# Gated recurrent and convolution mixer, routed mixture of experts, layer norms

A Trainium2 kernel in raw Bass, and a series of changes to it. Each change is traced through the code, then its result is given.

One hand-synchronised program runs on five queues. The sync and scalar queues load inputs and weights, the tensor engine projects `x` and mixes it, and the scalar and vector engines evaluate gates, convolutions and layer norms, with the Pool engine supplying constants and reciprocal square roots. The expert phase runs in blocks of 32 routed rows: the tensor engine multiplies gathered rows by gate-up weights from the two-slot `gu_buf`, and the activations by down weights from `dn_buf`. It then accumulates the results into PSUM banks 0 to 3, while the vector loop prepares `onehot`, `gated` and the activations for each block. Semaphores counted per block, such as `gu_used`, `rows_ps` and `back_ps`, order the engines, and the block counts in `bounds` tell the sync queue when a weight slot may be refilled.

## The inputs

The reference program's inputs, by name, type and shape:

~~~text
x: float32 [1, 256, 1024]
w_in: float32 [1, 1024, 2560]
conv_w: float32 [1, 3, 512]
lru_conv_w: float32 [1, 4, 512]
lru_conv_b: float32 [1, 512]
w_rgate: float32 [1, 8, 64, 64]
b_rgate: float32 [1, 512]
w_igate: float32 [1, 8, 64, 64]
b_igate: float32 [1, 512]
lru_lambda: float32 [1, 512]
w_out: float32 [1, 1024, 1024]
ln1_g: float32 [1, 1024]
ln1_b: float32 [1, 1024]
w_router: float32 [1, 1024, 32]
b_router: float32 [1, 32]
w_gate_up: float32 [1, 32, 1024, 2048]
b_gate_up: float32 [1, 32, 2048]
w_down: float32 [1, 32, 1024, 1024]
b_down: float32 [1, 32, 1024]
ln2_g: float32 [1, 1024]
ln2_b: float32 [1, 1024]
~~~

## The kernel

This version passes the check below. Parts that the changes do not touch are left out, as marked.

~~~python
from contextlib import ExitStack
import concourse.bass as bass
from concourse import mybir
F32 = mybir.dt.float32
BF16 = mybir.dt.bfloat16
I32 = mybir.dt.int32
U32 = mybir.dt.uint32
ALU = mybir.AluOpType
ACT = mybir.ActivationFunctionType
AX = mybir.AxisListType
P = 128
SLOTS = 32
GROUPS = P // SLOTS
LRU_C = 8.0
SWIGLU_LIMIT = 7.0
SWIGLU_ALPHA = 1.702
LN_EPS = 1e-5
TOP_K = 4
GELU_IN = 2.0 * (2.0 / 3.141592653589793) ** 0.5
GELU_CUBE = 0.044715
TINY = 1e-35
def trunk(nc, x, w_in, conv_w, lru_conv_w, lru_conv_b, w_rgate, b_rgate, w_igate, b_igate, lru_lambda, w_out,
          ln1_g, ln1_b, w_router, b_router, w_gate_up, b_gate_up, w_down, b_down, ln2_g, ln2_b, out):
    SEQ, D = x.shape[1], x.shape[2]
    KT = D // P
    TH = SEQ // P
    C = D // 2
    CT = C // P
    E = w_router.shape[2]
    F = w_down.shape[2]
    HD = w_rgate.shape[2]
    CW = conv_w.shape[1]
    LW = lru_conv_w.shape[1]
    alpha = (2.0 * x.shape[0]) ** 0.25
    assert (SEQ, D, E, F) == (256, 1024, 32, 1024) and 2 * HD == P
    QF = F // GROUPS
    MAXB = TOP_K * SEQ // SLOTS + E
    GC = 4
    DC = 2
    GK = KT // GC
    PIECE = 512
    RX, RG, CC, CH, CB = range(5)
    COLS = {RX: 3 * C, RG: 3 * C + C, CC: C, CH: 2 * C, CB: 0}
    with ExitStack() as ctx:
        def sb(name, shape, dt=F32):
            return ctx.enter_context(nc.sbuf_tensor(name, shape, dt))
        def sem(name):
            return ctx.enter_context(nc.semaphore(name))
# ... lines 49 to 83 left out
        def take(n):
            at[0] += n
            return scratch[:, at[0] - n:at[0]]
# ... lines 87 to 102 left out
        dn_extra = [late[:, 0, :], late[:, 1, :], mix_v[:, D:2 * D], turned_v[:, D:2 * D]]
        ident_v = ident[:].rearrange("p (j e) -> p j e", j=GROUPS)
        sel_bf = bias_sel[:].rearrange("p j s -> p (j s)")[:, 0:E].bitcast(BF16).rearrange("p (h e) -> p h e", h=TH)
        prm = small[:, 0:64]
        N_PRM = CT * (LW + CW + 4)
        off_lw, off_cw, off_lb, off_br, off_bi, off_lam = [CT * v for v in (0, LW, LW + CW, LW + CW + 1, LW + CW + 2, LW + CW + 3)]
        ps = ctx.enter_context(nc.psum_tensor("ps", [P, 8, 512], F32))
        HB, Y0, Y1, TB = 4, 5, 6, 7
        RB, YB = Y0, Y1
        def half(bank, n):
            return ps[:, bank, 256 * n:256 * n + 256]
        def mixed(h, c):
            return ps[:, 2 * h + c, :]
        def summed(h, c):
            return ps[:, 2 * c:2 * c + 2, QF * h:QF * (h + 1)]
        def like(v, tile):
            return tile.rearrange("p (a n) -> p a n", a=2) if len(v.shape) == 3 else tile
        S = {n: sem(n) for n in (
            "x_in0", "x_in1", "params_in", "matrices_in", "router_in", "wout_in0", "wout_in1", "ln1_in", "ln2_in", "bgu_in", "bdn_in", "extra_in", "stored",
            "ident_ok", "consts", "params_zero", "matrices_zero", "closed_zero",
            "params_ps", "params_ok", "xt_ps", "xt_act", "xt_dve", "proj", "rx_sb", "rg_sb", "cc_sb", "u_ok", "lam_ok", "lam_sig",
            "softplus_ok", "gates_ps", "gate_sb", "tanh_ok", "tanh_kept", "sqrt_ok", "gelu_in", "gelu_sig", "ch_used",
            "mix_lru", "mix_conv", "lru_out_ps", "out_ps",
            "var_ok", "centred", "rstd_ok", "x1_ok", "x1t_ps", "x1t_act", "x1t_dve", "lpart_ps", "lpart_sb", "logits_ps", "exp_in", "exp_ok",
            "gates_ok", "gates_t_ps", "gates_t_ok", "sel_ok", "rank_ps", "closed_ok", "closed_ps", "bounds_ok",
            "onehot0", "rows0_ps",
            "rows_t_ok", "sel_bias", "h_ps", "onehot_ok", "y_sb", "back_sb", "rows_ps", "gated_ok", "back_ps", "act_ok",
            "act_t_sb", "y_ps", "glu_ok", "lin_ok", "scaled_ok", "sig_ok",
            "acc_done", "fin_var", "fin_centred", "fin_rstd", "fin_ok", "dve_link", "pool_link")}
        w_in_s = [sem(f"w_in{i}") for i in range(5)]
        rx2_in = sem("rx2_in")
        gu_in = [[sem(f"gu_in{b}{c}") for c in range(GC)] for b in range(2)]
        dn_in = [sem(f"dn_in{c}") for c in range(DC)]
        gu_used = [sem(f"gu_used{c}") for c in range(GC - 1)] + [S["h_ps"]]
        dn_used = [sem("dn_used0"), S["y_ps"]]
        gu_src = w_gate_up[0].rearrange("e (p k) n -> e p (k n)", p=P)
        dn_src = w_down[0].rearrange("e (p q) n -> e p (q n)", p=P)
        DK = KT // DC
        GRUN, DRUN = GK * 2 * F, DK * D
        def gu_chunk(b, c):
            return gu_buf[:, b, GK * c:GK * (c + 1), :].rearrange("p k n -> p (k n)")
        def dn_chunk(c):
            return dn_buf[:, DK * c:DK * (c + 1), :].rearrange("p q n -> p (q n)")
        w_in_src = w_in[0].rearrange("(k p) n -> p k n", p=P)
        w_out_src = w_out[0].rearrange("(k p) n -> p k n", p=P)
        x_src = x[0].rearrange("(h p) d -> p h d", p=P)
        out_dst = out[0].rearrange("(h p) d -> p h d", p=P)
        block = ctx.enter_context(nc.Block())
        @block.sync
        def _(sp):
            def load_gu(e, b, c):
                return sp.dma_start(gu_chunk(b, c), gu_src[e][:, GRUN * c:GRUN * (c + 1)]).then_inc(gu_in[b][c], 16)
            def load_dn(e, c):
                return sp.dma_start(dn_chunk(c), dn_src[e][:, DRUN * c:DRUN * (c + 1)]).then_inc(dn_in[c], 16)
            for h in range(TH):
                sp.dma_start(xs[:, h, :], x_src[:, h, :]).then_inc(S[f"x_in{h}"], 16)
            sp.wait_ge(S["params_zero"], 1)
            row = 0
            for src, n in ((lru_conv_w[0].rearrange("k (i p) -> (k i) p", p=P), LW), (conv_w[0].rearrange("k (i p) -> (k i) p", p=P), CW),
                           (lru_conv_b[0].rearrange("(i p) -> i p", p=P), 1), (b_rgate[0].rearrange("(i p) -> i p", p=P), 1),
                           (b_igate[0].rearrange("(i p) -> i p", p=P), 1), (lru_lambda[0].rearrange("(i p) -> i p", p=P), 1)):
                sp.dma_start(params_in[row:row + n * CT, :], src).then_inc(S["params_in"], 16)
                row += n * CT
            half_p = PIECE // 2
            sp.dma_start(w_piece[:, piece_slot[RX], :, 0:half_p], w_in_src[:, :, COLS[RX]:COLS[RX] + half_p]).then_inc(w_in_s[RX], 16)
            sp.dma_start(w_piece[:, piece_slot[RX], :, half_p:], w_in_src[:, :, COLS[RX] + half_p:COLS[RX] + PIECE]).then_inc(rx2_in, 16)
            for i in (RG, CC, CH):
                sp.dma_start(w_piece[:, piece_slot[i]], w_in_src[:, :, COLS[i]:COLS[i] + PIECE]).then_inc(w_in_s[i], 16)
            sp.wait_ge(S["proj"], 1)
            sp.dma_start(w_piece[:, piece_slot[CB]], w_in_src[:, :, COLS[CB]:COLS[CB] + PIECE]).then_inc(w_in_s[CB], 16)
            for c in range(2):
                load_gu(0, 0, c)
            sp.wait_ge(S["proj"], 2)
            sp.dma_start(w_out_v[:, 0:CT], w_out_src[:, CT:KT]).then_inc(S["wout_in0"], 16)
            for c in range(2, GC):
                load_gu(0, 0, c)
            sp.wait_ge(S["gates_ps"], 2)
            sp.dma_start(late[:, 0, :], ln1_g[0:1, :].to_broadcast([P, D])).then_inc(S["ln1_in"], 16)
            sp.dma_start(late[:, 1, :], ln1_b[0:1, :].to_broadcast([P, D])).then_inc(S["ln1_in"], 16)
            sp.wait_ge(S["proj"], 3)
            sp.dma_start(w_out_v[:, CT:KT], w_out_src[:, 0:CT]).then_inc(S["wout_in1"], 16)
            sp.wait_ge(S["proj"], 4)
            load_gu(1, 1, 3)
            sp.wait_ge(S["proj"], 5)
            load_gu(1, 1, 0)
            bias_src = b_gate_up[0].rearrange("e (two j n) -> j e two n", two=2, j=GROUPS)
            for j in range(GROUPS):
                sp.dma_start(b_gu[E * j:E * (j + 1), :].rearrange("p (two n) -> p two n", two=2), bias_src[j]).then_inc(S["bgu_in"], 16)
            def load_extra(j):
                sp.dma_start(dn_extra[j], dn_src[1][:, D * j:D * (j + 1)]).then_inc(S["extra_in"], 16)
# ... lines 193 to 199 left out
            sp.wait_ge(S["out_ps"], 2 * TH)
            load_gu(1, 1, 2)
            sp.wait_ge(S["x1_ok"], 2 * TH)
            load_extra(0)
            load_extra(1)
            sp.wait_ge(S["lpart_ps"], 1)
            load_extra(2)
            for j in range(GROUPS):
                sp.dma_start(b_dn[E * j:E * (j + 1), :], b_down[0][:, QF * j:QF * (j + 1)]).then_inc(S["bdn_in"], 16)
            sp.wait_ge(S["bounds_ok"], 1)
            def blocks_before(e):
                return sp.value_load(bounds[0:1, bass.ds(e, 1)], min_val=1, max_val=MAXB)
            def stream_gu(e, b):
                used = blocks_before(e - 1)
                for c in range(GC):
                    sp.wait_ge(gu_used[c], used)
                    sp.dma_start(gu_chunk(b, c),
                                 gu_src[bass.ds(e, 1)].rearrange("o p r -> p (o r)")[:, GRUN * c:GRUN * (c + 1)]).then_inc(gu_in[b][c], 16)
            def stream_dn_chunk(e, c, used):
                sp.wait_ge(dn_used[c], used)
                sp.dma_start(dn_chunk(c), dn_src[bass.ds(e, 1)].rearrange("o p r -> p (o r)")[:, DRUN * c:DRUN * (c + 1)]).then_inc(dn_in[c], 16)
            def stream_dn(e):
                used = blocks_before(e)
                for c in range(DC):
                    stream_dn_chunk(e, c, used)
            stream_gu(2, 0)
            after_0 = blocks_before(1)
            stream_dn_chunk(1, 1, after_0)
            stream_dn_chunk(2, 0, after_0)
            stream_dn_chunk(2, 1, blocks_before(2))
            stream_gu(3, 1)
            with sp.Fori(2, E // 2) as pair:
                stream_dn(pair * 2 - 1)
                stream_gu(pair * 2, 0)
                stream_dn(pair * 2)
                stream_gu(pair * 2 + 1, 1)
            stream_dn(E - 1)
            sp.dma_start(late[:, 0, :], ln2_g[0:1, :].to_broadcast([P, D])).then_inc(S["ln2_in"], 16)
            sp.dma_start(late[:, 1, :], ln2_b[0:1, :].to_broadcast([P, D])).then_inc(S["ln2_in"], 16)
            for h in range(TH):
                for c in range(2):
                    sp.wait_ge(S["fin_ok"], 2 * h + c + 1)
                    sp.dma_start(out_dst[:, h, 512 * c:512 * c + 512], xs[:, h, 512 * c:512 * c + 512]).then_inc(S["stored"], 16)
            sp.wait_ge(S["stored"], 16 * 2 * TH)
        @block.gpsimd
        def _(pool):
            links = [0]
            def link(ins):
                links[0] += 1
                ins.then_inc(S["pool_link"], 1)
                pool.wait_ge(S["pool_link"], links[0])
            nc.gpsimd.memset(params_in, 0.0).then_inc(S["params_zero"], 1)
            link(nc.gpsimd.memset(ident[:], 0.0))
            nc.gpsimd.affine_select(out=ident[:], in_=ident[:], compare_op=ALU.not_equal, fill=1.0, base=0,
                                    pattern=[[-1, P]], channel_multiplier=1).then_inc(S["ident_ok"], 1)
            nc.gpsimd.memset(late[:, 0, 0:CT * P], 0.0).then_inc(S["matrices_zero"], 1)
            nc.gpsimd.memset(late[:, 1, 0:CT * P], 0.0).then_inc(S["matrices_zero"], 1)
            nc.gpsimd.iota(slot_iota[:], pattern=[[0, GROUPS], [1, SLOTS]], base=0, channel_multiplier=0,
                           allow_small_or_imprecise_dtypes=True)
            nc.gpsimd.iota(block_base[:], pattern=[[SLOTS, MAXB + 1]], base=0, channel_multiplier=0,
                           allow_small_or_imprecise_dtypes=True)
            nc.gpsimd.iota(part_iota[:], pattern=[[0, 1]], base=0, channel_multiplier=1,
                           allow_small_or_imprecise_dtypes=True)
            link(nc.gpsimd.memset(gated[:, 0, :], 1.0))
            link(nc.gpsimd.affine_select(out=gated[:, 1, :], in_=gated[:, 0, :], compare_op=ALU.is_gt, fill=0.0, base=0,
                                         pattern=[[1, P]], channel_multiplier=-1))
            nc.gpsimd.tensor_copy(before[:], gated[:, 1, :])
            nc.gpsimd.tensor_copy(ones_bf[:], gated[:, 0, :])
            pool.wait_ge(S["ident_ok"], 1)
            nc.gpsimd.tensor_scalar(scaled_ident[:], ident[:], alpha, None, ALU.mult)
            nc.gpsimd.memset(closed, 0.0).then_inc(S["closed_zero"], 1)
            nc.gpsimd.memset(small[:, 380:382], -0.5).then_inc(S["consts"], 1)
            for h in range(TH):
                pool.wait_ge(S["var_ok"], h + 1)
                nc.gpsimd.tensor_tensor(small[:, 374 + h:375 + h], small[:, 370 + h:371 + h], small[:, 380:381], ALU.pow).then_inc(S["rstd_ok"], 1)
            for h in range(TH):
                pool.wait_ge(S["fin_var"], h + 1)
                nc.gpsimd.tensor_tensor(small[:, 374 + h:375 + h], small[:, 370 + h:371 + h], small[:, 380:381], ALU.pow).then_inc(S["fin_rstd"], 1)
        @block.scalar
        def _(act):
            for b in (0, 2):
                act.wait_ge(S["xt_ps"], b + 1)
                nc.scalar.copy(turned[:, 2 * b:2 * b + 2, :], ps[:, b, :].rearrange("p (k t) -> p k t", k=2)).then_inc(S["xt_act"], 1)
            act.wait_ge(S["matrices_zero"], 2)
            for dst, src in ((wr_bd, w_rgate), (wi_bd, w_igate)):
                heads = src[0].rearrange("(i two) r c -> two r i c", two=2)
                for s in range(2):
                    act.dma_start(dst[HD * s:HD * (s + 1), :, HD * s:HD * (s + 1)], heads[s]).then_inc(S["matrices_in"], 16)
            act.dma_start(wr[:], w_router[0].rearrange("(k p) e -> p k e", p=P)).then_inc(S["router_in"], 16)
            act.dma_start(b_rout[:], b_router[0:1, :].to_broadcast([P, E])).then_inc(S["router_in"], 16)
            act.wait_ge(S["lam_ok"], 1)
            nc.scalar.activation(small[:, 80:84], small[:, 76:80], ACT.Sigmoid).then_inc(S["lam_sig"], 1)
            act.wait_ge(S["proj"], 1)
            for b in range(2):
                nc.scalar.copy(rx[:, 2 * b:2 * b + 2, LW - 1:], ps[:, 4 + b, :].rearrange("p (i t) -> p i t", i=2)).then_inc(S["rx_sb"], 1)
            act.wait_ge(S["proj"], 2)
            for b in range(2):
                nc.scalar.copy(gel[:, 2 * b:2 * b + 2, :], ps[:, 6 + b, :].rearrange("p (i t) -> p i t", i=2)).then_inc(S["rg_sb"], 1)
            for n, (dst, off) in enumerate(((rgate, off_br), (igate, off_bi))):
                act.wait_ge(S["gates_ps"], n + 1)
                act.wait_ge(S["params_ok"], 1)
                for i in range(CT):
                    nc.scalar.activation(dst[:, i, :], half(4 + 2 * n + i // 2, i % 2), ACT.Sigmoid,
                                         bias=prm[:, off + i:off + i + 1]).then_inc(S["gate_sb"], 1)
            act.wait_ge(S["softplus_ok"], 1)
            act.wait_ge(S["gate_sb"], CT)
            for i in range(CT):
                nc.scalar.activation(rgate[:, i, :], rgate[:, i, :], ACT.Tanh, scale=small[:, 64 + i:65 + i]).then_inc(S["tanh_ok"], 1)
            act.wait_ge(S["gelu_in"], 1)
            nc.scalar.activation(gel2, gel2, ACT.Sigmoid, scale=GELU_IN).then_inc(S["gelu_sig"], 1)
            act.wait_ge(S["tanh_kept"], 1)
            nc.scalar.activation(rgate, rgate, ACT.Sqrt).then_inc(S["sqrt_ok"], 1)
            act.wait_ge(S["proj"], 3)
            for b in range(2):
                nc.scalar.copy(cv[:, 2 * b:2 * b + 2, CW - 1:], ps[:, b, :].rearrange("p (i t) -> p i t", i=2)).then_inc(S["cc_sb"], 1)
            for n in range(3):
                act.wait_ge(S["x1t_ps"], n + 1)
                nc.scalar.copy(x1t[:, n // 2, CT * (n % 2):CT * (n % 2 + 1), :],
                               ps[:, 4 + n, :].rearrange("p (k t) -> p k t", k=CT)).then_inc(S["x1t_act"], 1)
            act.wait_ge(S["lpart_ps"], 1)
            nc.scalar.copy(glu[:], half(HB, 0)).then_inc(S["lpart_sb"], 1)
            act.wait_ge(S["exp_in"], 1)
            nc.scalar.activation(small[:, 128:192], small[:, 64:128], ACT.Sigmoid).then_inc(S["exp_ok"], 1)
            act.wait_ge(S["gates_t_ps"], 1)
            nc.scalar.copy(gates_t, half(TB, 0)).then_inc(S["gates_t_ok"], 1)
            act.wait_ge(S["bounds_ok"], 1)
            n_blocks = act.value_load(bounds[0:1, E:E + 1], min_val=1, max_val=MAXB)
            with act.Fori(0, n_blocks) as g:
                now = g + 1
                act.wait_ge(S["glu_ok"], now)
                nc.scalar.activation(sig[:], glu[:], ACT.Sigmoid, scale=SWIGLU_ALPHA).then_inc(S["sig_ok"], 1)
                act.wait_ge(S["back_ps"], now)
                nc.scalar.copy(back[:], half(TB, 0)).then_inc(S["back_sb"], 1)
                act.wait_ge(S["y_ps"], now)
                nc.scalar.copy(y_sb, half(YB, 0)).then_inc(S["y_sb"], 1)
        @block.vector
        def _(dve):
            V = nc.vector
            links = [0]
            def link(ins):
                links[0] += 1
                ins.then_inc(S["dve_link"], 1)
                dve.wait_ge(S["dve_link"], links[0])
            def in_blocks(v):
                return v.rearrange("p (a q) -> p q a", q=KT)
            V.memset(rx[:, :, 0:LW - 1], 0.0)
            V.memset(cv[:, :, 0:CW - 1], 0.0)
            for b in (1, 3):
                dve.wait_ge(S["xt_ps"], b + 1)
                V.tensor_copy(turned[:, 2 * b:2 * b + 2, :], ps[:, b, :].rearrange("p (k t) -> p k t", k=2)).then_inc(S["xt_dve"], 1)
            dve.wait_ge(S["params_ps"], 1)
            V.tensor_copy(prm, ps[:, TB, 0:64]).then_inc(S["params_ok"], 1)
            dve.wait_ge(S["consts"], 1)
            V.tensor_reduce(stack_ident[:], ident[:].rearrange("p (j e) -> p e j", e=E), AX.X, ALU.add)
# ... lines 354 to 402 left out
            link(V.tensor_tensor(gel, gel, gel2, ALU.mult))
            V.tensor_tensor(mix[:, CT:KT, :], u, gel, ALU.mult).then_inc(S["mix_lru"], 1)
            dve.wait_ge(S["proj"], 4)
            dve.wait_ge(S["cc_sb"], 2)
            for b in range(2):
# ... lines 408 to 410 left out
            for k in range(CW):
# ... lines 412 to 417 left out
                link(ins)
            dve.wait_ge(S["proj"], 5)
            for b in range(2):
                V.tensor_tensor(mix[:, 2 * b:2 * b + 2, :], mix[:, 2 * b:2 * b + 2, :],
# ... lines 422 to 425 left out
            def norm_stats(h, c):
                return V.bn_stats(stats[:, h, c, :], mixed(h, c))
            def final_stats(h, j):
                return V.bn_stats(final[:, h, j, :], ps[:, j, QF * h:QF * (h + 1)])
            def norm_variance(h, from_stats, var_sem):
                link(V.bn_aggr(mv[:, h, :], from_stats[:, h, :, :]))
                V.tensor_scalar(small[:, 370 + h:371 + h], mv[:, h, 1:2], LN_EPS, None, ALU.add).then_inc(var_sem, 1)
            def normalise(chunks, view, centred_sem, rstd_sem, done_sem):
                for n in range(len(chunks) + 1):
                    if n < len(chunks):
# ... lines 436 to 455 left out
            dve.wait_ge(S["x1t_ps"], 4)
            V.tensor_copy(x1t[:, 1, CT:KT, :], ps[:, 7, :].rearrange("p (k t) -> p k t", k=CT)).then_inc(S["x1t_dve"], 1)
            lg = small[:, 0:64].rearrange("p (h e) -> p h e", h=TH)
            shifted = small[:, 64:128].rearrange("p (h e) -> p h e", h=TH)
# ... lines 460 to 509 left out
            dve.wait_ge(S["rows0_ps"], 1)
            V.transpose(rows_t[:], in_blocks(half(Y0, 0))).then_inc(S["rows_t_ok"], 1)
            link(V.tensor_scalar(ex, sg, -1.0, 1.0, ALU.mult, ALU.add))
            link(V.reciprocal(ex, ex))
# ... lines 514 to 523 left out
            def pick(base, column):
                for h in range(TH):
                    ins = V.tensor_scalar(onehot[:, h], slot_iota[:], base, column(h), ALU.add, ALU.is_equal)
                return ins
            n_blocks = dve.value_load(bounds[0:1, E:E + 1], min_val=1, max_val=MAXB)
            with dve.Fori(0, n_blocks) as g:
                now = g + 1
                e = dve.value_load(expert_of[0:1, bass.ds(g, 1)], min_val=0, max_val=E - 1)
                e_next = dve.value_load(expert_of[0:1, bass.ds(now, 1)], min_val=0, max_val=E - 1)
                for h in range(TH):
                    ins = V.tensor_scalar(gated[:, h, :], onehot[:, h].rearrange("p j s -> p (j s)"), gates[:, h, bass.ds(e, 1)], None, ALU.mult)
                ins.then_inc(S["gated_ok"], 1)
                dve.wait_ge(S["gated_ok"], now)
                pick(block_base[:, bass.ds(now, 1)], lambda h: places[:, h, bass.ds(e_next, 1)]).then_inc(S["onehot_ok"], 1)
                dve.wait_ge(S["h_ps"], now)
                V.tensor_scalar(glu[:], half(HB, 0), SWIGLU_LIMIT, None, ALU.min).then_inc(S["glu_ok"], 1)
                V.tensor_scalar(lin[:], half(HB, 1), SWIGLU_LIMIT, -SWIGLU_LIMIT, ALU.min, ALU.max).then_inc(S["lin_ok"], 1)
                dve.wait_ge(S["lin_ok"], now)
                V.scalar_tensor_tensor(lin[:], lin[:], 1.0, glu[:], ALU.add, ALU.mult).then_inc(S["scaled_ok"], 1)
                dve.wait_ge(S["scaled_ok"], now)
                dve.wait_ge(S["sig_ok"], now)
                V.tensor_tensor(lin[:], lin[:], sig[:], ALU.mult).then_inc(S["act_ok"], 1)
                dve.wait_ge(S["act_ok"], now)
                V.transpose(act_t[:], in_blocks(lin[:])).then_inc(S["act_t_sb"], 1)
                dve.wait_ge(S["rows_ps"], now)
                V.transpose(rows_t[:], in_blocks(half(RB, 0))).then_inc(S["rows_t_ok"], 1)
                V.tensor_copy(bias_sel[:], ident_v[:, :, bass.ds(e_next, 1)].to_broadcast([P, GROUPS, SLOTS])).then_inc(S["sel_bias"], 1)
                dve.wait_ge(S["back_ps"], now)
            dve.wait_ge(S["ln2_in"], 32)
            dve.wait_ge(S["acc_done"], 1)
            for h in range(TH):
                for j in range(GROUPS):
                    ins = final_stats(h, j)
                link(ins)
                norm_variance(h, final, S["fin_var"])
            normalise([(h, c) for h in range(TH) for c in range(2)], summed, S["fin_centred"], S["fin_rstd"], S["fin_ok"])
        @block.tensor
        def _(pe):
            T = nc.tensor
            pe.wait_ge(S["ident_ok"], 1)
            def keep_warm(bank, n):
                for _ in range(n):
                    T.matmul(ps[:, bank, 0:P], ident[:], ident[:], start=True, stop=True)
            keep_warm(TB, 5)
            for h in range(TH):
                pe.wait_ge(S[f"x_in{h}"], 16)
                for k in range(KT):
                    ins = T.transpose(ps[:, k // 2, 256 * (k % 2) + P * h:256 * (k % 2) + P * (h + 1)], xs[:, h, P * k:P * (k + 1)], ident[:])
                    if k % 2 and h == TH - 1:
                        ins.then_inc(S["xt_ps"], 1)
            def project(i, banks):
                pe.wait_ge(w_in_s[i], 16)
                for c in range(CT):
                    if i == RX and c == CT // 2:
                        pe.wait_ge(S["params_in"], 16 * 6)
                        T.transpose(ps[:, TB, 0:P], params_in, ident[:]).then_inc(S["params_ps"], 1)
                        pe.wait_ge(rx2_in, 16)
                    for k in range(KT):
                        ins = T.matmul(half(banks[c // 2], c % 2), w_piece[:, piece_slot[i], k, P * c:P * (c + 1)], turned[:, k, :],
                                       start=(k == 0), stop=(k == KT - 1))
                ins.then_inc(S["proj"], 1)
            keep_warm(TB, 7)
            pe.wait_ge(S["xt_act"], 2)
            pe.wait_ge(S["xt_dve"], 2)
            project(RX, (4, 5))
            pe.wait_ge(S["params_ok"], 1)
            project(RG, (6, 7))
            pe.wait_ge(S["u_ok"], 2)
            pe.wait_ge(S["matrices_in"], 64)
            pe.wait_ge(S["rx_sb"], 2)
            pe.wait_ge(S["rg_sb"], 2)
            for n, wt in enumerate((wr_bd, wi_bd)):
                for i in range(CT):
                    ins = T.matmul(half(4 + 2 * n + i // 2, i % 2), wt[:, i, :], u[:, i, :], start=True, stop=True)
                ins.then_inc(S["gates_ps"], 1)
            project(CC, (0, 1))
            project(CH, (2, 3))
            pe.wait_ge(S["gate_sb"], CT)
            project(CB, (4, 5))
            pe.wait_ge(S["mix_lru"], 1)
            pe.wait_ge(S["wout_in0"], 16)
            pe.wait_ge(S["cc_sb"], 2)
            pe.wait_ge(S["ch_used"], 2)
            def mixer_out(n, h, c, k):
                return T.matmul(ps[:, 2 * h + c, :], mix[:, k, P * h:P * (h + 1)], w_out_v[:, n, 512 * c:512 * c + 512],
                                start=(n == 0), stop=(n == KT - 1))
            for n in range(CT):
                for h in range(TH):
# ... lines 612 to 621 left out
            def start_sum():
                for j in range(GROUPS):
                    for h in range(TH):
                        T.matmul(ps[:, j, QF * h:QF * (h + 1)], scaled_ident[:], xs[:, h, QF * j:QF * (j + 1)],
                                 start=(h == 0), stop=False, skip_group_check=True)
# ... lines 627 to 658 left out
            T.matmul(ps[:, TB, 2 * E:3 * E], ones_bf[:], sel_bf[:, 0, :], start=True, stop=False)
            T.matmul(ps[:, TB, 2 * E:3 * E], ones_bf[:], sel_bf[:, 1, :], start=False, stop=True).then_inc(S["rank_ps"], 1)
            def gather():
                for h in range(TH):
                    for j in range(GROUPS):
                        ins = T.matmul(ps[SLOTS * j:SLOTS * (j + 1), Y0, 0:QF], onehot[:, h, 0, :], xs[:, h, QF * j:QF * (j + 1)],
                                       start=(h == 0), stop=(h == TH - 1))
                return ins
            def turn(bank, src):
                for b in range(2):
                    ins = T.transpose(ps[:, bank, P * b:P * (b + 1)], src[:, P * b:P * (b + 1)], ident[:])
                return ins
            def combine(h, stationary, moving):
                for j in range(GROUPS):
                    ins = T.matmul(ps[:, j, QF * h:QF * (h + 1)], stationary[SLOTS * j:SLOTS * (j + 1), P * h:P * (h + 1)],
                                   moving[SLOTS * j:SLOTS * (j + 1), :], start=False, stop=False, skip_group_check=True)
                return ins
# ... lines 676 to 678 left out
            pe.wait_ge(S["closed_ok"], 1)
            T.transpose(ps[:, Y1, 0:P], closed, ident[:]).then_inc(S["closed_ps"], 1)
            pe.wait_ge(S["bgu_in"], 16 * GROUPS)
            keep_warm(HB, 1)
            def turn_gates():
                pe.wait_ge(S["gates_ok"], 1)
                for h in range(TH):
                    for j in range(GROUPS):
                        ins = T.matmul(ps[E * j:E * (j + 1), TB, P * h:P * (h + 1)], gates[:, h, :], ident[:], start=True, stop=True)
                ins.then_inc(S["gates_t_ps"], 1)
            def expert_block(prior, now, b, loads, down, first=False):
                pe.wait_ge(S["sel_bias"], now)
                for j in range(GROUPS):
                    T.matmul(ps[SLOTS * j:SLOTS * (j + 1), HB, :], bias_sel[:, j, :], b_gu, start=True, stop=False)
                pe.wait_ge(S["rows_t_ok"], now)
                for c in range(GC):
                    pe.wait_ge(gu_in[b][c], loads)
                    for k in range(GK * c, GK * (c + 1)):
                        for j in range(GROUPS):
                            ins = T.matmul(ps[SLOTS * j:SLOTS * (j + 1), HB, :],
                                           rows_t[:, k, :],
                                           gu_buf[:, b, k, :].rearrange("p (two n) -> p two n", two=2)[:, :, QF * j:QF * (j + 1)],
                                           start=False, stop=(k == KT - 1))
                    ins.then_inc(gu_used[c], 1)
                    if first and c == 1:
                        turn_gates()
                pe.wait_ge(S["onehot_ok"], now)
                gather().then_inc(S["rows_ps"], 1)
                if first:
                    start_sum()
                else:
                    pe.wait_ge(S["y_sb"], prior)
                    pe.wait_ge(S["back_sb"], prior)
                    for h in range(TH):
                        combine(h, back, y_sb)
                pe.wait_ge(S["gated_ok"], now)
                if first:
                    pe.wait_ge(S["gates_t_ok"], 1)
                turn(TB, gated[:].rearrange("p h n -> p (h n)")).then_inc(S["back_ps"], 1)
                pe.wait_ge(S["act_t_sb"], now)
                for m in range(DC):
                    landed, count, weights = down[m]
                    pe.wait_ge(landed, count)
                    for q in range(DK):
                        for j in range(GROUPS):
                            ins = T.matmul(ps[SLOTS * j:SLOTS * (j + 1), YB, 0:QF], act_t[:, DK * m + q, :],
                                           weights[q][:, QF * j:QF * (j + 1)],
                                           start=(m == 0 and q == 0), stop=(m == DC - 1 and q == DK - 1))
                    ins.then_inc(dn_used[m], 1)
            def down_at(m, count):
                return dn_in[m], count, [dn_buf[:, DK * m + j, :] for j in range(DK)]
            def expert(e, b, loads, down):
                first = pe.value_load(bounds[0:1, bass.ds(e, 1)], min_val=1, max_val=MAXB - 1)
                end = pe.value_load(bounds[0:1, bass.ds(e + 1, 1)], min_val=1, max_val=MAXB)
                with pe.Fori(first, end) as g:
                    expert_block(g, g + 1, b, loads, down)
            down_0 = [down_at(m, 16) for m in range(DC)]
            expert_block(0, 1, 0, 16, down_0, first=True)
            pe.wait_ge(S["bounds_ok"], 1)
            end = pe.value_load(bounds[0:1, 1:2], min_val=1, max_val=MAXB)
# ... lines 739 to 742 left out
            def pair_of_experts(pair):
                for b in range(2):
                    e = pair * 2 + b
                    expert(e, b, (pair + 1) * 16, [down_at(0, e * 16), down_at(1, (e + 1) * 16)])
            with pe.Fori(1, E // 2 - 1) as pair:
                pair_of_experts(pair)
            pe.wait_ge(S["bdn_in"], 16 * GROUPS)
            pe.wait_ge(S["gates_t_ok"], 1)
            for h in range(TH):
                combine(h, gates_t, b_dn)
            with pe.Fori(E // 2 - 1, E // 2) as pair:
                pair_of_experts(pair)
            n_blocks = pe.value_load(bounds[0:1, E:E + 1], min_val=1, max_val=MAXB)
            pe.wait_ge(S["y_sb"], n_blocks)
            pe.wait_ge(S["back_sb"], n_blocks)
            combine(0, back, y_sb)
            combine(1, back, y_sb).then_inc(S["acc_done"], 1)
_INS = ["x", "w_in", "conv_w", "lru_conv_w", "lru_conv_b", "w_rgate", "b_rgate", "w_igate", "b_igate", "lru_lambda", "w_out",
        "ln1_g", "ln1_b", "w_router", "b_router", "w_gate_up", "b_gate_up", "w_down", "b_down", "ln2_g", "ln2_b"]
def kernel(**inputs):
    import numpy as _np
    import concourse.bacc as _bacc
    from concourse.bass_utils import run_bass_kernel_spmd as _run
    nc = _bacc.Bacc("TRN2", target_bir_lowering=False, num_devices=1)
    arrays, args = {}, []
    for name in _INS:
        a = _np.ascontiguousarray(inputs[name])
        arrays[f"in_{name}_dram"] = a
        args.append(nc.dram_tensor(f"in_{name}_dram", a.shape, mybir.dt.from_np(a.dtype), kind="ExternalInput").ap())
    shape = _np.shape(inputs["x"])
    args.append(nc.dram_tensor("out_0_dram", shape, F32, kind="ExternalOutput").ap())
    trunk(nc, *args)
    r = _run(nc, [arrays], core_ids=[0])
    return r.results[0]["out_0_dram"]
~~~

## The check

Each version is built for the chip and then run in the instruction-level simulator with its race detector on. The run must end, and the outputs must be finite and agree with the reference within bounds. A version can fail by a data race (a PSUM bank conflict among them), a semaphore race, a deadlock, NaN or inf, wrong values, a read of memory that it has not written, or a refusal by the build. The simulator fills memory that was never written with NaN and refuses most reads of bytes that still belong to an earlier tile.

## Change 1, to the kernel above

~~~diff
--- before.py
+++ after.py
@@ -130,7 +130,7 @@
             "act_t_sb", "y_ps", "glu_ok", "lin_ok", "scaled_ok", "sig_ok",
             "acc_done", "fin_var", "fin_centred", "fin_rstd", "fin_ok", "dve_link", "pool_link")}
         w_in_s = [sem(f"w_in{i}") for i in range(5)]
-        rx2_in = sem("rx2_in")
+        rx_in = [sem(f"rx_in{i}") for i in range(3)]
         gu_in = [[sem(f"gu_in{b}{c}") for c in range(GC)] for b in range(2)]
         dn_in = [sem(f"dn_in{c}") for c in range(DC)]
         gu_used = [sem(f"gu_used{c}") for c in range(GC - 1)] + [S["h_ps"]]
@@ -156,16 +156,8 @@
                 return sp.dma_start(dn_chunk(c), dn_src[e][:, DRUN * c:DRUN * (c + 1)]).then_inc(dn_in[c], 16)
             for h in range(TH):
                 sp.dma_start(xs[:, h, :], x_src[:, h, :]).then_inc(S[f"x_in{h}"], 16)
-            sp.wait_ge(S["params_zero"], 1)
-            row = 0
-            for src, n in ((lru_conv_w[0].rearrange("k (i p) -> (k i) p", p=P), LW), (conv_w[0].rearrange("k (i p) -> (k i) p", p=P), CW),
-                           (lru_conv_b[0].rearrange("(i p) -> i p", p=P), 1), (b_rgate[0].rearrange("(i p) -> i p", p=P), 1),
-                           (b_igate[0].rearrange("(i p) -> i p", p=P), 1), (lru_lambda[0].rearrange("(i p) -> i p", p=P), 1)):
-                sp.dma_start(params_in[row:row + n * CT, :], src).then_inc(S["params_in"], 16)
-                row += n * CT
-            half_p = PIECE // 2
-            sp.dma_start(w_piece[:, piece_slot[RX], :, 0:half_p], w_in_src[:, :, COLS[RX]:COLS[RX] + half_p]).then_inc(w_in_s[RX], 16)
-            sp.dma_start(w_piece[:, piece_slot[RX], :, half_p:], w_in_src[:, :, COLS[RX] + half_p:COLS[RX] + PIECE]).then_inc(rx2_in, 16)
+            for k0, k1, landed in ((0, 2, rx_in[0]), (2, 4, rx_in[1]), (4, KT, rx_in[2])):
+                sp.dma_start(w_piece[:, piece_slot[RX], k0:k1, :], w_in_src[:, k0:k1, COLS[RX]:COLS[RX] + PIECE]).then_inc(landed, 16)
             for i in (RG, CC, CH):
                 sp.dma_start(w_piece[:, piece_slot[i]], w_in_src[:, :, COLS[i]:COLS[i] + PIECE]).then_inc(w_in_s[i], 16)
             sp.wait_ge(S["proj"], 1)
@@ -209,9 +201,9 @@
             sp.wait_ge(S["bounds_ok"], 1)
             def blocks_before(e):
                 return sp.value_load(bounds[0:1, bass.ds(e, 1)], min_val=1, max_val=MAXB)
-            def stream_gu(e, b):
+            def stream_gu(e, b, chunks=range(GC)):
                 used = blocks_before(e - 1)
-                for c in range(GC):
+                for c in chunks:
                     sp.wait_ge(gu_used[c], used)
                     sp.dma_start(gu_chunk(b, c),
                                  gu_src[bass.ds(e, 1)].rearrange("o p r -> p (o r)")[:, GRUN * c:GRUN * (c + 1)]).then_inc(gu_in[b][c], 16)
@@ -277,6 +269,13 @@
                 nc.gpsimd.tensor_tensor(small[:, 374 + h:375 + h], small[:, 370 + h:371 + h], small[:, 380:381], ALU.pow).then_inc(S["fin_rstd"], 1)
         @block.scalar
         def _(act):
+            act.wait_ge(S["params_zero"], 1)
+            row = 0
+            for src, n in ((lru_conv_w[0].rearrange("k (i p) -> (k i) p", p=P), LW), (conv_w[0].rearrange("k (i p) -> (k i) p", p=P), CW),
+                           (lru_conv_b[0].rearrange("(i p) -> i p", p=P), 1), (b_rgate[0].rearrange("(i p) -> i p", p=P), 1),
+                           (b_igate[0].rearrange("(i p) -> i p", p=P), 1), (lru_lambda[0].rearrange("(i p) -> i p", p=P), 1)):
+                act.dma_start(params_in[row:row + n * CT, :], src).then_inc(S["params_in"], 16)
+                row += n * CT
             for b in (0, 2):
                 act.wait_ge(S["xt_ps"], b + 1)
                 nc.scalar.copy(turned[:, 2 * b:2 * b + 2, :], ps[:, b, :].rearrange("p (k t) -> p k t", k=2)).then_inc(S["xt_act"], 1)
@@ -574,18 +573,27 @@
             def project(i, banks):
                 pe.wait_ge(w_in_s[i], 16)
                 for c in range(CT):
-                    if i == RX and c == CT // 2:
-                        pe.wait_ge(S["params_in"], 16 * 6)
-                        T.transpose(ps[:, TB, 0:P], params_in, ident[:]).then_inc(S["params_ps"], 1)
-                        pe.wait_ge(rx2_in, 16)
                     for k in range(KT):
                         ins = T.matmul(half(banks[c // 2], c % 2), w_piece[:, piece_slot[i], k, P * c:P * (c + 1)], turned[:, k, :],
                                        start=(k == 0), stop=(k == KT - 1))
                 ins.then_inc(S["proj"], 1)
-            keep_warm(TB, 7)
-            pe.wait_ge(S["xt_act"], 2)
-            pe.wait_ge(S["xt_dve"], 2)
-            project(RX, (4, 5))
+            def project_first(banks):
+                for k in range(KT):
+                    if k in (0, 4):
+                        pe.wait_ge(S["xt_act"], k // 4 + 1)
+                    if k in (2, 6):
+                        pe.wait_ge(S["xt_dve"], k // 4 + 1)
+                    if k in (0, 2, 4):
+                        pe.wait_ge(rx_in[k // 2], 16)
+                    if k == KT - 1:
+                        pe.wait_ge(S["params_in"], 16 * 6)
+                        T.transpose(ps[:, TB, 0:P], params_in, ident[:]).then_inc(S["params_ps"], 1)
+                    for c in range(CT):
+                        ins = T.matmul(half(banks[c // 2], c % 2), w_piece[:, piece_slot[RX], k, P * c:P * (c + 1)], turned[:, k, :],
+                                       start=(k == 0 and c % 2 == 0), stop=(k == KT - 1), skip_group_check=True)
+                ins.then_inc(S["proj"], 1)
+            keep_warm(TB, 2)
+            project_first((4, 5))
             pe.wait_ge(S["params_ok"], 1)
             project(RG, (6, 7))
             pe.wait_ge(S["u_ok"], 2)
~~~

The first projection becomes k-outer over three `rx_in` loads with one `start` per bank, the parameter loads move to the scalar queue, and `stream_gu` gains a `chunks` argument that no call passes. Two things are to be checked: whether both column groups of each bank begin without stale or lost sums in `project_first`, and whether its `xt_act`, `xt_dve` and `rx_in` waits cover each slice of `turned` and `w_piece` read.

`project_first((4, 5))` runs `k` outside and `c` inside, so at `k == 0` it visits c = 0, 1 in bank 4 and c = 2, 3 in bank 5. `start` is set for c = 0 and 2 only. The Trainium skill's PSUM page says such a matmul clears the written-bits of its whole 2 KiB bank on the quadrants it writes, here all four. Columns 256 to 511 are therefore clear when c = 1 or 3 arrives, and are overwritten; k = 1 to 7 then add. The transpose of `params_in` goes to bank 7, so no sum is disturbed.

Scalar copies fill `turned` 0:2 and 4:6, vector copies 2:4 and 6:8. The waits are `xt_act` 1 at k = 0, `xt_dve` 1 at k = 2, `xt_act` 2 at k = 4 and `xt_dve` 2 at k = 6. The `rx_in` loads cover 0:2, 2:4 and 4:8 and are awaited at 0, 2 and 4, so every slice is covered.

The six parameter loads still bring `params_in` to 96. Their `params_zero` wait needs only the Pool engine's first memset, which waits for nothing.

Verdict: it passes the check.

Result: the version passed the check.

## Change 2, on top of change 1

~~~diff
--- before.py
+++ after.py
@@ -218,8 +218,9 @@
             after_0 = blocks_before(1)
             stream_dn_chunk(1, 1, after_0)
             stream_dn_chunk(2, 0, after_0)
+            stream_gu(3, 1, range(0, GC // 2))
             stream_dn_chunk(2, 1, blocks_before(2))
-            stream_gu(3, 1)
+            stream_gu(3, 1, range(GC // 2, GC))
             with sp.Fori(2, E // 2) as pair:
                 stream_dn(pair * 2 - 1)
                 stream_gu(pair * 2, 0)
~~~

The first two chunks of `stream_gu(3, 1)` are issued before `stream_dn_chunk(2, 1, ...)`, and the other two after it. Two things are to be checked: whether the early `gu_used` waits can be met without the `dn_buf` chunk queued behind them, and whether `gu_used[0]` and `gu_used[1]` at `blocks_before(2)` mean that expert 1 has finished reading those chunks of `gu_buf`.

The early call waits for `gu_used[0]` and `gu_used[1]` to reach `blocks_before(2)`, which is `bounds[2]`, the number of blocks of experts 0 and 1. The load now queued behind it, `stream_dn_chunk(2, 1, blocks_before(2))`, itself waits for `dn_used[1]` to reach the same number. No block below `bounds[2]` can therefore need that load. Within a block `gu_used[0]` and `gu_used[1]` rise in the gate-up loop, ahead of `ins.then_inc(dn_used[m], 1)`, so the early waits are met before the wait behind them and close no circle.

Each `expert_block` raises `gu_used[c]` once, on the last matmul of chunk `c`. The TensorE page of the Trainium skill says matmuls complete in program order. A count of `bounds[2]` thus means blocks 0 to `bounds[2]` - 1 have read the chunk, expert 1's in slot 1 among them. Expert 2's blocks read slot 0.

The two calls together still issue chunks 0 to 3 once each. Every `gu_in[1][c]` gets its second 16, and expert 3 awaits `(pair + 1) * 16` = 32.

Verdict: it passes the check.

Result: the version passed the check.

## Change 3, to the kernel above

~~~diff
--- before.py
+++ after.py
@@ -755,8 +755,8 @@
             n_blocks = pe.value_load(bounds[0:1, E:E + 1], min_val=1, max_val=MAXB)
             pe.wait_ge(S["y_sb"], n_blocks)
             pe.wait_ge(S["back_sb"], n_blocks)
-            combine(0, back, y_sb)
-            combine(1, back, y_sb).then_inc(S["acc_done"], 1)
+            for h in range(TH):
+                combine(h, back, y_sb).then_inc(S["acc_done"], 1)
 _INS = ["x", "w_in", "conv_w", "lru_conv_w", "lru_conv_b", "w_rgate", "b_rgate", "w_igate", "b_igate", "lru_lambda", "w_out",
         "ln1_g", "ln1_b", "w_router", "b_router", "w_gate_up", "b_gate_up", "w_down", "b_down", "ln2_g", "ln2_b"]
 def kernel(**inputs):
~~~

The last two `combine` calls become a loop in which each call increments `acc_done`, while the vector engine's wait is left as it was. Two things are to be checked: whether `dve.wait_ge(S["acc_done"], 1)` means that both halves are summed before `final_stats` and `normalise` read them, and whether `combine(1, back, y_sb)` is kept apart from vector reads of the same `ps` banks.

`combine` issues four matmuls, j = 0 to 3, into `ps[:, j, QF * h:QF * (h + 1)]` and returns the last one, which carries the increment. In the new loop `acc_done` becomes 1 when `combine(0, back, y_sb)` ends and 2 when the call for h = 1 ends. The vector engine waits for `ln2_in`, which DMAs raise, and for `acc_done` at 1, then runs `final_stats(0, 0)`. That count covers the first half only; the second half may still be accumulating.

With `QF` = 256, `final_stats(0, 0)` reads columns 0 to 255 of bank 0, and the first matmul of the h = 1 call writes columns 256 to 511 of bank 0. The bytes are disjoint, but the bank and all four quadrants are the same. The Trainium skill's PSUM page forbids two engines there at once, reads included.

The tensor engine goes from one call to the next without a wait, so nothing separates that write from the vector read. The clash on `ps` comes before `final_stats(1, j)` could read unfinished sums.

Verdict: it fails with a data race.

Result: the version failed with a data race.

~~~text
PsumBankConflict: PSUM bank conflict (core 0): DVE READ(ps) and the earlier PE WRITE(ps) both use PSUM bank 0, partitions 0-31, and nothing orders them: the earlier instruction is PE instruction #4274 and engine DVE is only synchronized with PE instructions through #4273. Two engines may not access one 2048-byte PSUM bank within the same 32-partition quadrant at the same time, reads included and whether or not their bytes overlap (here partitions 0-127 on PE and 0-127 on DVE): the bank is one single-ported RAM per partition and the hardware does not arbitrate. On trn2 the NEFF runs to completion and NRT reports TRAINIUM_NC_ERROR_TYPE_PSUM_COLLISION (NRT_EXEC_COMPLETED_WITH_ERR, code 1004), a colliding read can return corrupted data and a colliding Activation or DVE write is mostly dropped; measured for every pairing of a PE write, an Activation read or write and a DVE read or write in one block, clean across quadrants and across banks. Order the two with a semaphore wait, or put them on different banks. (neuron-cc's scheduler fences such pairs, in a pass concourse does not run; Tile serializes the accesses to each PSUM bank.)
[cut]
~~~

## Change 4, to the kernel above

~~~diff
--- before.py
+++ after.py
@@ -548,7 +548,6 @@
                 dve.wait_ge(S["rows_ps"], now)
                 V.transpose(rows_t[:], in_blocks(half(RB, 0))).then_inc(S["rows_t_ok"], 1)
                 V.tensor_copy(bias_sel[:], ident_v[:, :, bass.ds(e_next, 1)].to_broadcast([P, GROUPS, SLOTS])).then_inc(S["sel_bias"], 1)
-                dve.wait_ge(S["back_ps"], now)
             dve.wait_ge(S["ln2_in"], 32)
             dve.wait_ge(S["acc_done"], 1)
             for h in range(TH):
~~~

The vector engine's wait on `back_ps` at the end of each block iteration is removed. Two things are to be checked: whether the tensor engine's `turn` of `gated` is still ordered before the next iteration's write of `gated`, and whether the remaining `rows_ps` wait orders the `gather` reads of `onehot` before the next `pick` rewrites it.

In each block the tensor engine issues `gather().then_inc(S["rows_ps"], 1)`, then `start_sum()` or the two `combine` calls, then `turn` on `gated`, which raises `back_ps`. The vector trip's last remaining wait on the tensor engine is `dve.wait_ge(S["rows_ps"], now)`. After it come a transpose, the copy into `bias_sel`, and the next trip's write of `gated[:, 0, :]`.

Take block 0. `rows_ps` at 1 proves that `gather` has finished, and nothing issued after it. Eight `start_sum` matmuls and the `gates_t_ok` wait still stand between it and the first transpose of `turn`, which reads `gated[:, 0, :]`. The vector engine may start its second trip meanwhile. Its later `sig_ok` wait comes after the write, so it cannot help. The read and the rewrite of `gated` are unordered.

For `onehot`, the last matmul of `gather` carries `rows_ps`, and the next `pick` follows that wait in the vector stream. This place holds, so the race lies on `gated` alone.

Verdict: it fails with a data race.

Result: the version failed with a data race.

~~~text
RaceCondition: Single-core race (core 0)
WRITE(gated) without proper synchronization with prior op READ(gated) which is PE instruction #358, but this WRITE is only synchronized with PE instructions through #349.
Prior Instruction I-1211 :  PE Matmult wait:S[gates_t_ok]>=1 out=[dt.float32@ps_set+3584:[[4096, 128], [1, 128]]] in=[dt.float32@ident_set:[[128, 128], [1, 128]], dt.float32@gated_set:[[256, 128], [1, 128]]] start_tensor_calc=True stop_tensor_calc=True is_transpose=True tile_size=(128, 128) tile_position=(0, 0) 
[cut]
~~~

## Change 5, to the kernel above

~~~diff
--- before.py
+++ after.py
@@ -548,10 +548,9 @@
                 dve.wait_ge(S["rows_ps"], now)
                 V.transpose(rows_t[:], in_blocks(half(RB, 0))).then_inc(S["rows_t_ok"], 1)
                 V.tensor_copy(bias_sel[:], ident_v[:, :, bass.ds(e_next, 1)].to_broadcast([P, GROUPS, SLOTS])).then_inc(S["sel_bias"], 1)
-                dve.wait_ge(S["back_ps"], now)
             dve.wait_ge(S["ln2_in"], 32)
-            dve.wait_ge(S["acc_done"], 1)
-            for h in range(TH):
+            for h in range(TH):
+                dve.wait_ge(S["acc_done"], h + 1)
                 for j in range(GROUPS):
                     ins = final_stats(h, j)
                 link(ins)
@@ -712,8 +711,6 @@
                     for h in range(TH):
                         combine(h, back, y_sb)
                 pe.wait_ge(S["gated_ok"], now)
-                if first:
-                    pe.wait_ge(S["gates_t_ok"], 1)
                 turn(TB, gated[:].rearrange("p h n -> p (h n)")).then_inc(S["back_ps"], 1)
                 pe.wait_ge(S["act_t_sb"], now)
                 for m in range(DC):
~~~

The vector loop's `back_ps` wait and the first block's `gates_t_ok` wait are removed, and the final statistics wait for `acc_done` at `h + 1`. Two things are to be checked: whether the tensor engine raises `acc_done` to every awaited count, and whether `turn` stays ordered against the vector engine's rewrite of `gated` and the scalar engine's copy of bank `TB` to `gates_t`.

The tensor engine raises `acc_done` on one line, `combine(1, back, y_sb).then_inc(S["acc_done"], 1)`, so the count ends at 1. The vector loop asks for 1 at h = 0 and for 2 at h = 1, which can never be met. That wait stands behind the whole block loop, so an earlier fault is met before it.

In block 0 `turn_gates` writes columns 0 to 255 of bank `TB`, and the scalar engine reads them in `nc.scalar.copy(gates_t, half(TB, 0))`. The tensor engine then passes `gather` and `start_sum` and lets `turn` write the same columns. Its remaining waits there include `onehot_ok` and `gated_ok`, which the vector engine raises in trip 0 before its first wait on the scalar engine in that trip, `sig_ok`. No wait puts the `turn` write after the scalar read, so the two engines conflict in bank 7.

Without the `back_ps` wait the rewrite of `gated` is unordered against `turn` as well. That fault needs the second vector trip, whereas the bank conflict is complete at block 0's `turn`.

Verdict: it fails with a data race.

Result: the version failed with a data race.

~~~text
PsumBankConflict: PSUM bank conflict (core 0): PE WRITE(ps) and the earlier Activation READ(ps) both use PSUM bank 7, partitions 0-31, and nothing orders them: the earlier instruction is Activation instruction #35 and engine PE is only synchronized with Activation instructions through #34. Two engines may not access one 2048-byte PSUM bank within the same 32-partition quadrant at the same time, reads included and whether or not their bytes overlap (here partitions 0-127 on Activation and 0-127 on PE): the bank is one single-ported RAM per partition and the hardware does not arbitrate. On trn2 the NEFF runs to completion and NRT reports TRAINIUM_NC_ERROR_TYPE_PSUM_COLLISION (NRT_EXEC_COMPLETED_WITH_ERR, code 1004), a colliding read can return corrupted data and a colliding Activation or DVE write is mostly dropped; measured for every pairing of a PE write, an Activation read or write and a DVE read or write in one block, clean across quadrants and across banks. Order the two with a semaphore wait, or put them on different banks. (neuron-cc's scheduler fences such pairs, in a pass concourse does not run; Tile serializes the accesses to each PSUM bank.)
[cut]
~~~

## Change 6, to the kernel above

~~~diff
--- before.py
+++ after.py
@@ -548,10 +548,9 @@
                 dve.wait_ge(S["rows_ps"], now)
                 V.transpose(rows_t[:], in_blocks(half(RB, 0))).then_inc(S["rows_t_ok"], 1)
                 V.tensor_copy(bias_sel[:], ident_v[:, :, bass.ds(e_next, 1)].to_broadcast([P, GROUPS, SLOTS])).then_inc(S["sel_bias"], 1)
-                dve.wait_ge(S["back_ps"], now)
             dve.wait_ge(S["ln2_in"], 32)
-            dve.wait_ge(S["acc_done"], 1)
-            for h in range(TH):
+            for h in range(TH):
+                dve.wait_ge(S["acc_done"], h + 1)
                 for j in range(GROUPS):
                     ins = final_stats(h, j)
                 link(ins)
~~~

The vector loop's closing wait on `back_ps` is removed, and the final statistics wait for `acc_done` at `h + 1` inside the loop over halves. Two things are to be checked: whether the tensor engine increments `acc_done` often enough for every value of `h`, and whether `turn` finishes reading `gated` before the next block's vector write to it.

`acc_done` is incremented by one line, `combine(1, back, y_sb).then_inc(S["acc_done"], 1)`; the call for half 0 carries no increment. The final count is 1. At h = 0 the vector engine asks for 1, at h = 1 for 2, and the second wait would park it for good. Those waits follow the block loop, so they are reached only after every block.

Inside the loop the vector engine fills `gated` at the top of a trip, and the tensor engine reads it in `turn`, which raises `back_ps`. The trip now ends with `rows_ps` as its last wait on the tensor engine. `rows_ps` is raised by `gather`, which precedes `turn`; in block 0 the eight matmuls of `start_sum()` and the `gates_t_ok` wait lie between them.

With `rows_ps` at 1 the vector engine finishes its transpose and `bias_sel` copy and enters trip two, writing `gated[:, 0, :]`. The first transpose of block 0's `turn` reads that slice, and no wait places it earlier. The race on `gated` is met in trip two, ahead of the unmeetable `acc_done` wait.

Verdict: it fails with a data race.

Result: the version failed with a data race.

~~~text
RaceCondition: Single-core race (core 0)
WRITE(gated) without proper synchronization with prior op READ(gated) which is PE instruction #358, but this WRITE is only synchronized with PE instructions through #349.
Prior Instruction I-1212 :  PE Matmult wait:S[gates_t_ok]>=1 out=[dt.float32@ps_set+3584:[[4096, 128], [1, 128]]] in=[dt.float32@ident_set:[[128, 128], [1, 128]], dt.float32@gated_set:[[256, 128], [1, 128]]] start_tensor_calc=True stop_tensor_calc=True is_transpose=True tile_size=(128, 128) tile_position=(0, 0) 
[cut]
~~~
